# A change to a kernel

A Trainium2 kernel in Tile. Each change is traced through the code before it is run; then its result is given, and at the end why.

## The inputs

From the reference program:

~~~python
D_MODEL = 2048
BATCH = 1
SEQ = 256
DEPTH = 1
GRID_W = 64
CTX_LEN = 256
EPS = 1e-6
M_HEADS = 8
M_HEAD_DIM = 128
M_WIDTH = M_HEADS * M_HEAD_DIM
M_CHUNK = 128
CONV_K = 5
F_BIAS_LO = 3.0
F_BIAS_HI = 6.0
A_HEADS = 8
A_HALF_DIM = 64
A_V_DIM = 2 * A_HALF_DIM
A_WIDTH = A_HEADS * A_V_DIM
Q_BLOCK = 128
ROPE_BASE = 10000.0
P_HEADS = 8
N_KEYS = 128
N_EXPERTS = N_KEYS * N_KEYS
P_KEY_DIM = 256
P_TOPK = 16
TOKEN_BLOCK = 128
IN_SIZES = (M_WIDTH, M_WIDTH, M_WIDTH, M_WIDTH, 4 * M_HEADS, A_WIDTH, A_WIDTH, A_WIDTH, D_MODEL, D_MODEL)
P_IN = sum(IN_SIZES)
GATE_OFFSET = 4 * M_WIDTH
DEPTH_2 = 2
GLA_HEADS = 4
GLA_DK = D_MODEL // 16
GLA_DV = D_MODEL // 8
GLA_LOWRANK = 16
GLA_TAU = 16.0
GLA_CHUNK = 64
FOX_HEADS = 8
FOX_DH = D_MODEL // 16
FOX_W = FOX_HEADS * FOX_DH
FOX_BLOCK = 128
S5_WIDTH = D_MODEL
S5_GROUP_CH = 16
S5_GROUPS = S5_WIDTH // S5_GROUP_CH
S5_STATE = 64
N_EVEN = (DEPTH_2 + 1) // 2
N_ODD = DEPTH_2 // 2
AB_IN = sum(AB_SIZES)
def setup_inputs(seed=0):
    out = dict(first_inputs(seed))
    for name, value in second_inputs(seed + 1).items():
        if name != "x":
            out[name + "_2"] = value
    return out
def setup_inputs(seed=0):
    import zlib
    import numpy as np
    out = dict(_drawn_inputs(seed))
    spreads = {}
    factors = {'norm1_w': 8.0,
     'conv_b': 8.0,
     'm_norm_w': 8.0,
     'lambdas': 5.681,
     'a_norm_w': 8.0,
     'norm2_w': 8.0,
     'w_pq': 2.993,
     'expert_u': 3.36,
     'expert_v': 2.983,
     'ab_norm_g_2': 6.401,
     'gla_alpha_b_2': 37.712,
     'gla_head_g_2': 47.542,
     'fox_f_b_2': 5.645,
     'c_norm_g_2': 47.564,
     's5_lambda_re_2': 64.0,
     's5_lambda_im_2': 41.736,
     's5_log_step_2': 44.0,
     's5_b_re_2': 58.272,
     's5_b_im_2': 58.856,
     's5_c_re_2': 58.496,
     's5_c_im_2': 58.936,
     'glu_b_2': 64.0,
     'final_norm_g_2': 31.779}
    for name, (base, spread) in spreads.items():
        noise = np.random.default_rng([zlib.crc32(name.encode()), seed]).standard_normal(out[name].shape)
        drawn = base * np.exp(spread * noise) if base else spread * noise
        out[name] = jnp.asarray(drawn.astype(out[name].dtype))
    for name, factor in factors.items():
        out[name] = (out[name] * factor).astype(out[name].dtype)
    return out
~~~

## The kernel

This version passes the check below. Parts that the changes do not touch are left out, as marked.

~~~python
import math
from contextlib import ExitStack
from functools import partial
import concourse.bass as bass
import concourse.tile as tile
from concourse import mybir
from concourse._compat import with_exitstack
F32 = mybir.dt.float32
F32R = mybir.dt.float32r
BF16 = mybir.dt.bfloat16
I32 = mybir.dt.int32
U32 = mybir.dt.uint32
AF = mybir.ActivationFunctionType
OP = mybir.AluOpType
AX = mybir.AxisListType
PSUM = bass.MemoryType.PSUM
# ... lines 17 to 22 left out
DBG, DBGW = None, 0
def row_bcast(ap, n, offset=0, parts=128):
    return bass.AP(tensor=ap.tensor, offset=ap.offset + offset, ap=[[0, parts], [1, n]])
@with_exitstack
def body(ctx, tc, A, out):
    nc = tc.nc
    cst = ctx.enter_context(tc.tile_pool(name="cst", bufs=1))
    stm = ctx.enter_context(tc.tile_pool(name="stm", bufs=2))
    pg = ctx.enter_context(tc.tile_pool(name="pg", bufs=1))
    wk = ctx.enter_context(tc.tile_pool(name="wk", bufs=2))
    psm = ctx.enter_context(tc.tile_pool(name="psm", bufs=4, space=PSUM))
# ... lines 34 to 36 left out
    def page(name, shape, dt=F32):
        return pg.tile(shape, dt, name=name, tag="pg", bufs=NPG)
    def t2(shape, dt, name):
        return wk.tile(shape, dt, name=name, tag="t2", bufs=19)
    def mmb(name="mm"):
        return psm.tile([128, 512], F32, name=name, tag="mm", bufs=4)
    def smb(name="sm"):
        return pss.tile([128, 512], F32, name=name, tag="sm", bufs=4)
    def dbg(name, *aps):
# ... lines 46 to 48 left out
        for ap in aps:
            n = 1
            for s in ap.shape[1:]:
                n *= s
            dst = out[0:ap.shape[0], off:off + n]
            if len(ap.shape) == 3:
                dst = dst.rearrange("p (a b) -> p a b", a=ap.shape[1])
            if len(ap.shape) == 4:
                dst = dst.rearrange("p (a b c) -> p a b c", a=ap.shape[1], b=ap.shape[2])
# ... lines 58 to 60 left out
    def cload(name, shape, src=None, eng=None):
        t = cst.tile(shape, F32, name=name)
        (eng or nc.gpsimd).dma_start(out=t[:], in_=A[name] if src is None else src)
        return t
    cT = cload("cT", [128, 16, 2], eng=nc.sync)
    ident = cload("ident", [128, 128], eng=nc.sync)
# ... lines 67 to 71 left out
    def rstd_from(ss, n, name):
        shp = list(ss.shape)
# ... lines 74 to 89 left out
    def rstd4(ss):
        s1 = wk.tile([128, 2], F32, name="s1", tag="s1")
        nc.vector.tensor_reduce(out=s1[:], in_=ss[:], axis=AX.X, op=OP.add)
        return rstd_from(s1, 2048, "sqs")
    last_split, paced = [None], [False]
    def split(hi, lo, src):
        nc.scalar.copy(out=hi, in_=src)
        last_split[0] = nc.vector.tensor_tensor(out=lo, in0=src, in1=hi.bitcast(F32), op=OP.subtract)
    def due(then, X, at):
        todo = [then]
        def X_(k, i):
            if todo and k >= at:
                todo.pop()()
            return X(k, i)
# ... lines 104 to 107 left out
    bg, bg2, bg3, bg4, bg5 = [], [], [], [], []
    lanes = bg4, bg3, bg2, bg5, bg
    def pump(n=1):
        for lane in lanes:
            m = n
            while m > 0 and lane:
# ... lines 114 to 117 left out
                except StopIteration:
                    lane.pop(0)
    def flush():
        while any(lanes):
# ... lines 122 to 125 left out
    def wstream(src, K, cw=512, kr=4, rawp=None, beside=True, eng=None):
        for k4 in range(0, K, kr):
            raw = rawp("raw", [128, kr, cw]) if rawp else stm.tile([128, kr, cw], F32, name="raw", tag="raw", bufs=2)
            (eng or nc.sync).dma_start(out=raw[:], in_=src[:, k4:k4 + kr, :])
# ... lines 130 to 134 left out
                hi = stm.tile([128, kr // 4, cw], F32R, name="whi", tag="whi", bufs=NSP)
# ... lines 136 to 139 left out
    def tok_block(src, K, X, tiles):
        ps = [mmb() for _ in tiles]
        for k, wh, wl in wstream(src, K):
            for i, tt in enumerate(tiles):
                xh, xl = X(k, tt)
# ... lines 145 to 147 left out
            for i, tt in enumerate(tiles):
                nc.tensor.matmul(ps[i][:], lhsT=X(k, tt)[0], rhs=wl, start=False, stop=(k == K - 1))
        return ps
    def chan_mms(ps, k, wh, wl, XT, K, js_):
        def mms(w, x, j, i, start, stop):
            o = ps[i][j // 2][:, (j % 2) * 256:(j % 2) * 256 + 256]
            nc.tensor.matmul(o, lhsT=w[:, j * 128:(j + 1) * 128], rhs=x, start=start, stop=stop, skip_group_check=True)
# ... lines 155 to 162 left out
    def chan_block(src, K, XT, nparts):
        ps = [[mmb() for _ in range(2)] for _ in range(nparts)]
# ... lines 165 to 169 left out
    def token_row(r, name):
        ps = smb()
        for tt in range(2):
            nc.tensor.matmul(ps[:, tt * 128:tt * 128 + 128], lhsT=r[:, tt:tt + 1].to_broadcast([128, 128]), rhs=ident[:],
# ... lines 174 to 185 left out
    def chan_pages(name):
# ... lines 187 to 190 left out
        def tok(k, tt):
            s_ = slice(tt * 128, tt * 128 + 128)
            return hi[k // 8][:, k % 8, s_], lo[k // 8][:, k % 8, s_]
        return chan, tok
    def chan_part(xs, j, gcol, chan):
        for k2, ps in turned(xs, j):
            for k in range(2):
# ... lines 198 to 200 left out
                nc.vector.scalar_tensor_tensor(out=l_, in0=p_, scalar=gcol[:, kk:kk + 1], in1=h_.bitcast(F32),
                                               op0=OP.mult, op1=OP.subtract)
# ... lines 203 to 207 left out
    def x_norm():
# ... lines 209 to 211 left out
        for i in range(4):
# ... lines 213 to 219 left out
            nc.vector.tensor_reduce(out=ss1[:], in_=ss4[:], axis=AX.X, op=OP.add)
# ... lines 221 to 232 left out
    dr = ctx.enter_context(tc.tile_pool(name="dr", bufs=1, space=bass.MemoryType.DRAM))
    scr_z = dr.tile([2, 4, 64, 2, 64], F32, name="scr_z")
    scr_c = dr.tile([4, 128, 2048], F32, name="scr_c")
    scr_k = dr.tile([8, 32, 8, 128], F32, name="scr_k")
    scr_u = dr.tile([8, 128, 512], F32, name="scr_u")
    scr_y = dr.tile([8, 128, 512], F32, name="scr_y")
    r4 = cst.tile([128, 64], F32, name="r4")
    scr_p = dr.tile([128, 768], F32, name="scr_p")
    scr_r = dr.tile([128, 4, 2, 1024], F32, name="scr_r")
    def s5_prep():
# ... lines 243 to 245 left out
        def new():
            return sp[:, free.pop(), :]
# ... lines 248 to 255 left out
        def tt(o, a_, b_, op, eng=None):
            (eng or V).tensor_tensor(out=o, in0=a_, in1=b_, op=op)
# ... lines 258 to 304 left out
        def cmul(ore, oim, xr, xi, yr, yi):
# ... lines 306 to 309 left out
            tt(ore, a_, b_, OP.subtract)
            tt(oim, t_, n_, OP.add)
        lv = [(new(), new()) for _ in range(6)]
# ... lines 313 to 320 left out
        tt(r4[:], a_, a_, OP.mult)
        yield
        for hf in range(2):
# ... lines 324 to 326 left out
            for l in range(6):
                m = 1 << l
                for p0 in range(0, 32, 16 if l == 5 else 32):
                    ps_ = slice(p0, p0 + (16 if l == 5 else 32))
                    n = ps_.stop - p0
                    pr, pi = (v[:, hf * 32 + p0:hf * 32 + ps_.stop, None].to_broadcast([128, n, m]) for v in lv[l])
# ... lines 333 to 339 left out
                    tt(nr_, nr_, w0, OP.subtract)
# ... lines 341 to 343 left out
            for i, t in enumerate((Rre, Rim)):
                G.dma_start(out=scr_r[:, hf * 2:hf * 2 + 2, i, :], in_=t[:].rearrange("p (q a) b -> p q (a b)", q=2))
# ... lines 346 to 366 left out
        tt(ci, a_, b_, OP.subtract)
        tt(ci, ci, den, OP.mult)
        G.dma_start(out=scr_p[:, 0:640], in_=pw[:].rearrange("p a b c -> p (a b c)"))
        for i, c_ in enumerate((cr, ci)):
            G.dma_start(out=scr_p[:, 640 + i * 64:704 + i * 64], in_=c_)
        yield
    def s5_prep2():
# ... lines 374 to 380 left out
        def tt(o, a_, b_, op, eng=None):
            (eng or V).tensor_tensor(out=o, in0=a_, in1=b_, op=op)
        kt = page("kz", [32, 2, 4, 128])
        G.memset(kt[:], 0.0)
        bd = [t2([128, 2, 4, 2, 16], F32, "s5bd") for _ in range(2)]
# ... lines 386 to 392 left out
        def px(i, e):
            w = pw[:, i, 0:4, e * 4:e * 4 + 4]
            return w.rearrange("p j q -> p q j")[:, :, :, None].to_broadcast([128, 4, 4, 16])
        def cx(c_):
            return c_[:, :, None, :].to_broadcast([128, 4, 4, 16])
        def store(e):
            nc.sync.dma_start(out=scr_k[e // 2][:, (e % 2) * 4:(e % 2) * 4 + 4, :], in_=kt[:, e % 2])
        nxt = load(0)
        for _ in range(8):
# ... lines 402 to 404 left out
        def both(c_):
            return c_[:, None, :].to_broadcast([128, 4, 64])
        for i in range(2):
            tt(z[:, i], pw[:, i, 1:5, :], both(cr), OP.mult)
            tt(w[:, i], pw[:, 1 - i, 1:5, :], both(ci), OP.mult, G)
            tt(z[:, i], z[:, i], w[:, i], OP.add if i else OP.subtract)
        yield
        yield
        for i in range(2):
# ... lines 414 to 418 left out
            for gi in range(2):
                G.dma_start(out=scr_z[gi, :, :, i, :].rearrange("s p e -> p s e"), in_=zt[:, :, gi * 64:gi * 64 + 64])
            yield
        for e in range(16):
# ... lines 423 to 425 left out
            def bx(c_):
                return c_[:, e * 4:e * 4 + 4, None].to_broadcast([128, 4, 16])
# ... lines 428 to 431 left out
            for gi in range(2):
                gs = slice(gi * 64, gi * 64 + 64)
                tt(bd[par][gs, 0, :, gi, :], bb[gs, 0], bb[gs, 1], OP.subtract)
                tt(bd[par][gs, 1, :, gi, :], bb[gs, 2], bb[gs, 3], OP.add)
            ctab = t2([128, 4, 2, 4, 16], F32, "s5c")
            c0, c1 = ctab[:, :, 0], ctab[:, :, 1]
            wr, wi = t2([128, 4, 4, 16], F32, "s5w"), t2([128, 4, 4, 16], F32, "s5w")
            tt(wi[:], cx(bc[:, 3]), px(0, e), OP.mult, G)
            tt(c0, cx(bc[:, 2]), px(0, e), OP.mult)
            tt(wr[:], cx(bc[:, 3]), px(1, e), OP.mult)
            tt(c0, c0, wr[:], OP.subtract)
# ... lines 443 to 446 left out
            V.scalar_tensor_tensor(out=c1, in0=c1, scalar=-1.0, in1=wi[:], op0=OP.mult, op1=OP.subtract)
# ... lines 448 to 456 left out
            nc.sync.dma_start(out=scr_c[q][:, p0 * 128:p0 * 128 + 512], in_=ctab[:].rearrange("p a b c d -> p (a b c d)"))
            yield
        store(15)
    BLK = {n: i for i, n in enumerate(["qm", "km", "vm", "zm", "qa", "ka", "va", "ga", "ga2", "gb", "gb2"])}
# ... lines 461 to 467 left out
    def raw_first(name, shape):
        if len(firsts) < 2:
            firsts.append(0)
            return stm.tile(shape, F32, name="raw", tag="raw", bufs=2)
        return page(name, shape)
    def mod_block(b):
# ... lines 474 to 479 left out
        bg.append(mod_cols(b, mrow))
    def mod_cols(b, mrow):
# ... lines 482 to 485 left out
        nc.vector.tensor_tensor(out=modc[:, b], in0=p4[:, :, 0:2],
                                in1=bmod[:, b * 4:b * 4 + 4, None].to_broadcast([128, 4, 2]), op=OP.add)
# ... lines 488 to 490 left out
    def h_chunk(c):
        ks = slice(c * 4, c * 4 + 4)
        nc.vector.scalar_tensor_tensor(out=amod[:, ks, :], in0=modc[:, 4 + c], scalar=1.0,
                                       in1=nw1[:, ks, None].to_broadcast([128, 4, 2]), op0=OP.add, op1=OP.mult)
# ... lines 495 to 498 left out
        for kk in range(4 * c, 4 * c + 4):
            k = kk % 8
            for part in range(2):
# ... lines 502 to 506 left out
                nc.vector.tensor_tensor(out=hTl[i][:, k, :], in0=t[:, k, :], in1=hTh[i][:, k, :].bitcast(F32), op=OP.subtract)
            yield
    def H_tok(k, tt):
        i = (tt // 2) * 2 + k // 8
        s = slice((tt % 2) * 128, (tt % 2) * 128 + 128)
# ... lines 512 to 515 left out
    ps_ka = [[mmb() for _ in range(2)] for _ in range(2)]
    ps_qa = [[smb() for _ in range(2)]]
    ws_ka = wstream(wblk("ka", 0), 16, beside=False, eng=nc.gpsimd)
    ws_qa = wstream(wblk("qa", 0), 16, beside=False, eng=nc.gpsimd)
    def early(c):
# ... lines 521 to 525 left out
        for _ in range(LATE[c]):
# ... lines 527 to 539 left out
    bg.append(x_norm())
    rate[0] = XRATE
    for c in range(4):
# ... lines 543 to 547 left out
        bg.append(early(c))
# ... lines 549 to 558 left out
        raw = load(0)
# ... lines 560 to 572 left out
    def mod_end(v, j, acc):
        ps = smb()
        cs = slice(j * 512, j * 512 + 512)
# ... lines 576 to 584 left out
    def mod_narrow(v):
# ... lines 586 to 591 left out
        for n in range(64):
            if n < 62:
                raws.append(load(n + 2))
            raw = raws.pop(0)
# ... lines 596 to 631 left out
    bg.append(mod_vector(2))
    rate[0] = 0.75
    for half in range(2):
# ... lines 635 to 651 left out
    for half in range(2):
# ... lines 653 to 665 left out
    nc.vector.tensor_reduce(out=lsc[:, 0:2], in_=lj[:], axis=AX.X, op=OP.add)
    nc.scalar.activation(out=lsc[:, 0:2], in_=lsc[:, 0:2], func=AF.Exp)
    nlam = cst.tile([128, 1], F32, name="nlam")
    nc.vector.tensor_tensor(out=nlam[:], in0=lsc[:, 1:2], in1=lsc[:, 0:1], op=OP.subtract)
# ... lines 670 to 672 left out
    def attend():
        def probs(h, tt):
            e, rl = [], []
            for m in range(2):
                ms = slice(m * 64, m * 64 + 64)
# ... lines 678 to 681 left out
                nc.vector.tensor_reduce(out=mx[:, 0:1], in_=ps[:], axis=AX.X, op=OP.max)
# ... lines 683 to 722 left out
    def normed_turn(o, ss, factor, hi, lo, slow):
        rr = rstd_from(ss, 128, "hn")
        for _ in range(slow):
            yield
        for k2 in range(0, 10, 2):
# ... lines 728 to 734 left out
            for _ in range(slow):
                yield
    def to_chan(src, nk, hi, lo):
        for k2 in range(0, nk, 2):
# ... lines 739 to 745 left out
            nc.vector.tensor_tensor(out=l_, in0=p3, in1=h_.bitcast(F32), op=OP.subtract)
# ... lines 747 to 753 left out
    def conv(dst, ct, tmp, np_):
        acc = t2([128, 2, 256], F32, "cacc")
        a_, t_ = acc[:, 0:np_, :], tmp[:, 0:np_, :]
        nc.scalar.activation(out=a_, in_=t_, func=AF.Identity, scale=convw[:, ct, 2:3], bias=convb[:, ct:ct + 1])
        for j in (0, 1, 3, 4):
            d = j - 2
            lo_, hi_ = max(0, -d), 256 - max(0, d)
            nc.vector.scalar_tensor_tensor(out=a_[:, :, lo_:hi_], in0=t_[:, :, lo_ + d:hi_ + d],
                                           scalar=convw[:, ct, j:j + 1], in1=a_[:, :, lo_:hi_],
# ... lines 763 to 765 left out
    bg.append(attend())
    rate[0] = 2
    for half in range(2):
# ... lines 769 to 775 left out
    while bg:
# ... lines 777 to 782 left out
    bg.append(normed_turn(ydo, yss, lambda tt, h: anw[:], ydh[:], ydl[:], 4))
    rate[0] = 2.2
    for half in range(2):
# ... lines 786 to 801 left out
    for k in range(16):
        for part in range(2):
# ... lines 804 to 807 left out
            nc.tensor.matmul(o, lhsT=wh, rhs=xh, start=first, stop=False, skip_group_check=True)
            nc.tensor.matmul(o, lhsT=wh, rhs=xl, start=False, stop=False, skip_group_check=True)
            nc.tensor.matmul(o, lhsT=wl, rhs=xh, start=False, stop=last, skip_group_check=True)
# ... lines 811 to 814 left out
    def log_sigmoid(dst, x, shape, tag):
        ab = t2(shape, F32, tag + "a")
# ... lines 817 to 819 left out
        nc.vector.scalar_tensor_tensor(out=dst, in0=x, scalar=0.0, in1=ab[:], op0=OP.min, op1=OP.subtract)
# ... lines 821 to 837 left out
    nc.vector.tensor_tensor(out=rR[:], in0=rI[:], in1=rB[:], op=OP.subtract)
# ... lines 839 to 854 left out
    def mlstm(heads):
        for h in heads:
            pn = smb()
            for d in range(2):
                rrow = d * 32 + h
                nc.tensor.matmul(pn[:, d * 256:d * 256 + 256], lhsT=ident[0:64, rrow:rrow + 1].to_broadcast([64, 128]),
# ... lines 861 to 880 left out
            for sp in range(2):
# ... lines 882 to 887 left out
                for d in range(2):
                    if sp == 1:
                        rng = [(slice(0, 2), slice(0, 256), slice(2, 4))]
                    elif d == 0:
                        rng = [(slice(0, 1), slice(0, 256), slice(0, 1)), (slice(1, 2), slice(128, 256), slice(1, 2))]
                    else:
                        rng = [(slice(0, 1), slice(0, 128), slice(0, 1)), (slice(1, 2), slice(0, 256), slice(1, 2))]
# ... lines 895 to 898 left out
            for tt in range(2):
                po = smb()
                for d in range(2):
                    sts = [2, 3] + ([0, 1] if (d == 0) == (tt == 1) else [tt])
                    o = po[:, d * 256:d * 256 + 129]
                    for i, st in enumerate(sts):
# ... lines 905 to 916 left out
    for half in range(2):
# ... lines 918 to 924 left out
        bg.append(mlstm(range(half * 4, half * 4 + 4)))
# ... lines 926 to 929 left out
    for half in range(2):
        bb = brow("zm", half)
        ps = tok_block(wblk("zm", half), 16, H_tok, range(2))
        cs = slice(half * 512, half * 512 + 512)
# ... lines 934 to 944 left out
    bg.append(normed_turn(hm, hss, lambda tt, h: zs[h // 4, tt][:, (h % 4) * 128:(h % 4) * 128 + 128], ymh[:], yml[:], 2))
    rate[0] = 1
    def gate_block(nm, j, X):
        bb = brow(nm, j)
        ps = tok_block(A["w_in"][BLK[nm] * 2 + j], 16, X, range(2))
        tiles = []
# ... lines 951 to 964 left out
    for j in range(4):
# ... lines 966 to 969 left out
        if j == 0:
            flush()
            bg.append(mod_vector(3))
# ... lines 973 to 986 left out
    def M_tok(k, tt):
        s = slice(tt * 128, tt * 128 + 128)
# ... lines 989 to 1002 left out
    bg.append(mod_vector(5))
    rate[0] = 0.36
    for j in range(4):
        cs = slice(j * 512, j * 512 + 512)
# ... lines 1007 to 1023 left out
    def h2_part(kk):
# ... lines 1025 to 1028 left out
        if kk % 3 < 2:
            nc.vector.scalar_tensor_tensor(out=l_, in0=t, scalar=s2c[:, kk:kk + 1], in1=h_.bitcast(F32),
                                           op0=OP.add, op1=OP.subtract)
        else:
            nc.gpsimd.tensor_scalar(out=t, in0=t, scalar1=s2c[:, kk:kk + 1], scalar2=None, op0=OP.add)
            nc.gpsimd.tensor_tensor(out=l_, in0=t, in1=h_.bitcast(F32), op=OP.subtract)
    def H2_chan(k, i):
        while len(h2_done) < min(16, k + 4):
# ... lines 1037 to 1079 left out
    def u_unit(n):
# ... lines 1081 to 1083 left out
        for r in range(2):
            for k, uh, ul in wstream(A["u_t"][2 * n + r], 16, 128, 16):
                o = ps[:, r * 256:r * 256 + 256]
                xh, xl = h2h[k // 8][:, k % 8, :], h2l[k // 8][:, k % 8, :]
                nc.tensor.matmul(o, lhsT=uh, rhs=xh, start=(k == 0 and r == 0), stop=False, skip_group_check=True)
                nc.tensor.matmul(o, lhsT=uh, rhs=xl, start=False, stop=False, skip_group_check=True)
                late.append((k, ul, xh))
                if k % 4 == 3:
                    for k_, w_, x_ in late:
                        nc.tensor.matmul(o, lhsT=w_, rhs=x_, start=False, stop=(k_ == 15 and r == 1), skip_group_check=True)
# ... lines 1094 to 1096 left out
    slot = cst.tile([128, 2, 256], BF16, name="slot")
    gpart = cst.tile([128, 3, 256], BF16, name="gpart")
    def choose():
        for tt in range(2):
# ... lines 1101 to 1103 left out
            nc.gpsimd.tensor_tensor(out=cand[:], in0=v1[:, tt, :, 0, :, None].to_broadcast([128, 8, 16, 16]),
                                    in1=v1[:, tt, :, 1, None, :].to_broadcast([128, 8, 16, 16]), op=OP.add)
# ... lines 1106 to 1113 left out
            for p in range(2):
# ... lines 1115 to 1122 left out
                for h in range(8):
                    nc.vector.tensor_tensor(out=oh[:, h], in0=pf[:, h, :, None].to_broadcast([128, 16, 16]),
                                            in1=iof[:, None, :].to_broadcast([128, 16, 16]), op=OP.is_equal)
                nc.gpsimd.tensor_tensor(out=oh[:], in0=oh[:], in1=i1f[:, :, p, None, :].to_broadcast([128, 8, 16, 16]), op=OP.mult)
                yield
                sl = t2([128, 8, 16], F32, "sl")
                nc.vector.tensor_reduce(out=sl[:], in_=oh[:], axis=AX.X, op=OP.add)
# ... lines 1130 to 1132 left out
            nc.vector.tensor_tensor(out=g[:], in0=tsc[:], in1=tsc[:, :, 0:1].to_broadcast([128, 8, 16]), op=OP.subtract)
            nc.scalar.activation(out=g[:], in_=g[:], func=AF.Exp)
            sm = wk.tile([128, 8], F32, name="sm8", tag="sm8")
            nc.vector.tensor_reduce(out=sm[:], in_=g[:], axis=AX.X, op=OP.add)
            nc.vector.reciprocal(out=sm[:], in_=sm[:])
            nc.vector.tensor_tensor(out=g[:], in0=g[:], in1=sm[:, :, None].to_broadcast([128, 8, 16]), op=OP.mult)
            ps = smb()
            for i, src in enumerate((sel[0], sel[1], g)):
                transpose(ps[:, i * 128:i * 128 + 128], src[:].rearrange("p a b -> p (a b)"))
            ts_ = slice(tt * 128, tt * 128 + 128)
# ... lines 1143 to 1145 left out
            for i in range(3):
                nc.vector.tensor_copy(out=gpart[:, i, ts_], in_=rest[:])
                if i < 2:
                    nc.vector.tensor_tensor(out=rest[:], in0=rest[:], in1=gpart[:, i, ts_], op=OP.subtract)
            yield
    def scatter(half, G):
        G += [page(f"G{i}", [128, 8, 256]) for i in range(8)]
        def one_hots(tb):
            oh2 = t2([128, 8, 128], BF16, "oh2")
            nc.vector.tensor_tensor(out=oh2[:], in0=iot[:, None, :].to_broadcast([128, 8, 128]),
                                    in1=slot[:, 1, tb:tb + 8, None].to_broadcast([128, 8, 128]), op=OP.is_equal)
            e1 = t2([128, 8, 64], BF16, "e1")
            nc.vector.tensor_tensor(out=e1[:], in0=iot[:, None, half * 64:half * 64 + 64].to_broadcast([128, 8, 64]),
                                    in1=slot[:, 0, tb:tb + 8, None].to_broadcast([128, 8, 64]), op=OP.is_equal)
            oh1 = [t2([128, 8, 64], BF16, "oh1") for _ in range(3)]
            for i in range(3):
                nc.gpsimd.tensor_tensor(out=oh1[i][:], in0=e1[:],
                                        in1=gpart[:, i, tb:tb + 8, None].to_broadcast([128, 8, 64]), op=OP.mult)
            return oh2, oh1
        while bg2:
# ... lines 1166 to 1181 left out
    class Half:
# ... lines 1183 to 1197 left out
        def rest(self, n):
            wl = t2([128, 2, 256], F32R, "wl_")
            nc.vector.tensor_tensor(out=wl[:], in0=self.a.pop(n)[:], in1=self.w[n][0][:].bitcast(F32), op=OP.subtract)
# ... lines 1201 to 1215 left out
        def run(self, done, after):
            self.ps = [[mmb() for _ in range(4)], [smb() for _ in range(4)]]
            for n in range(31):
# ... lines 1219 to 1223 left out
                for r in range(2):
                    pump()
                    raw = self.raw(n, r, stm.tile([128, 2048], F32, name="raw", tag="raw", bufs=2))
                    for b in range(4):
                        bs = slice(b * 512, b * 512 + 512)
                        vh = stm.tile([128, 512], F32R, name="whi", tag="whi", bufs=NSP)
# ... lines 1230 to 1236 left out
                        if n >= 29 and b % 2 == 1:
                            bs = slice((n - 29) * 1024 + (b // 2) * 512, (n - 29) * 1024 + (b // 2) * 512 + 512)
                            split(tail[r][1][:, bs], tail[r][2][:, bs], tail[r][0][:, bs])
            flush()
            for b in range(4):
                bs = slice(b * 512, b * 512 + 512)
# ... lines 1243 to 1249 left out
    def first_half():
        for _ in range(4):
# ... lines 1252 to 1257 left out
        for _ in range(4):
            yield
        for tt in range(2):
            for b in range(4):
                cs = slice(b * 512, b * 512 + 512)
# ... lines 1263 to 1269 left out
    bg.append(scatter(0, G0))
# ... lines 1271 to 1280 left out
    bg.append(s5_prep())
    v0.run(lambda ps, tt, b: nc.scalar.copy(out=acc[tt][:, b * 512:b * 512 + 512], in_=ps[:]), lambda b: None)
    paced[0] = False
    bg.append(scatter(1, G1))
# ... lines 1285 to 1290 left out
    bg.append(first_half())
    ss, sw = sums4("fn1"), sums4("fn2")
    xw, A_chan, A_tok = [], None, None
    def x2_end(ps, tt, b):
        if b == 0:
            xw.append(page(f"xw{tt}", [128, 2048]))
        cs = slice(b * 512, b * 512 + 512)
# ... lines 1298 to 1316 left out
    ABK = {n: i for i, n in enumerate(["gq", "gk", "fq0", "fq1", "fk0", "fk1", "gv0", "gv1", "fv0", "fv1",
                                       "gg0", "gg1", "fg0", "fg1"])}
    sv = wk.tile([128, 2], F32, name="sv", tag="sv")
    nc.vector.tensor_reduce(out=sv[:], in_=ss[:], axis=AX.X, op=OP.add)
    s2 = wk.tile([128, 2], F32, name="s2", tag="s2")
    nc.vector.tensor_reduce(out=s2[:], in_=sw[:], axis=AX.X, op=OP.add)
# ... lines 1323 to 1327 left out
    def chan_out(src, K, X, dst, scale=1.0):
        ps = chan_block(src, K, X, 1)[0]
        for i in range(2):
            nc.vector.scalar_tensor_tensor(out=dst[:, 2 * i:2 * i + 2, :], in0=ps[i][:].rearrange("p (a b) -> p a b", a=2),
                                           scalar=scale, in1=R[:, None, :].to_broadcast([128, 2, 256]),
# ... lines 1333 to 1335 left out
    def tok_out(nm, dst, X):
        for half in range(2):
            ps = tok_block(abw(f"{nm}{half}"), 16, X, range(2))
# ... lines 1339 to 1341 left out
    bg.append(s5_prep2())
# ... lines 1343 to 1383 left out
    for i in range(2):
# ... lines 1385 to 1389 left out
        nc.vector.tensor_tensor(out=gx[:, 2 * i:2 * i + 2, :], in0=ps[:].rearrange("p (a b) -> p a b", a=2),
                                in1=alb[:, 2 * i:2 * i + 2, None].to_broadcast([128, 2, 256]), op=OP.add)
# ... lines 1392 to 1395 left out
    nc.vector.scalar_tensor_tensor(out=gx[:], in0=gx[:], scalar=0.0, in1=gab[:], op0=OP.min, op1=OP.subtract)
# ... lines 1397 to 1417 left out
    for l in range(9):
        m = 1 << l
        if l < 8:
# ... lines 1421 to 1424 left out
            ref = bv[:, :, 0, m - 1:m].to_broadcast([128, n_, m])
            if l < 7:
                nc.vector.tensor_tensor(out=Ev[:, :, 1, :], in0=bv[:, :, 1, :], in1=ref, op=OP.subtract)
            else:
                nc.vector.tensor_copy(out=Ev[:, :, 1, :], in_=bv[:, :, 1, :])
            nc.vector.tensor_tensor(out=Ev[:, :, 0, :], in0=ref, in1=bv[:, :, 0, :], op=OP.subtract)
# ... lines 1431 to 1439 left out
        for tt in range(2 if l != 7 else 1):
            ps = smb()
            for h in range(4):
                ls = slice(tt * 128, tt * 128 + 128)
                rs_ = ls if l != 7 else slice(128, 256)
                nc.tensor.matmul(ps[:, h * 128:h * 128 + 128], lhsT=L[:, h, ls], rhs=R[:, h, rs_], start=True, stop=True)
            p3 = ps[:].rearrange("p (a b) -> p a b", a=4)
            if l == 7:
                nc.scalar.copy(out=AT7[:], in_=p3)
            else:
                mi = l if l < 7 else 7
                nc.vector.copy_predicated(out=AT[tt][:], mask=lvm[:, mi, None, :].bitcast(U32).to_broadcast([128, 4, 128]),
                                          data=p3)
    mix = [page(f"mix{tt}", [128, 2048]) for tt in range(2)]
    for tt in range(2):
        for hp in range(2):
            po = smb()
            for j in range(2):
                h = hp * 2 + j
                o = po[:, j * 256:j * 256 + 256]
                if tt == 1:
                    nc.tensor.matmul(o, lhsT=AT7[:, h, :], rhs=gv[:, 0, h * 256:h * 256 + 256], start=True, stop=False)
                nc.tensor.matmul(o, lhsT=AT[tt][:, h, :], rhs=gv[:, tt, h * 256:h * 256 + 256], start=(tt == 0), stop=True)
            nc.scalar.copy(out=mix[tt][:, hp * 512:hp * 512 + 512], in_=po[:])
    if dbg("gla", mix[0][:, 0:1024], mix[1][:, 0:1024]):
        return
    cneg = t2([128, 128], F32, "cneg")
    nc.gpsimd.dma_start(out=cneg[:], in_=A["cneg"])
    for h in range(8):
        for tt in range(2):
            n_ = 128 + tt * 128
            ts_ = slice(tt * 128, tt * 128 + 128)
            ps = smb()
            o = ps[:, 0:n_]
            nc.tensor.matmul(o, lhsT=fq[:, h, ts_], rhs=fk[:, h, 0:n_], start=True, stop=False)
            nc.tensor.matmul(o, lhsT=identS[:, 32 + h:33 + h].to_broadcast([64, 128]), rhs=frow[:, 0:n_],
                             start=False, stop=False)
            nc.tensor.matmul(ps[:, n_ - 128:n_], lhsT=ident[:], rhs=cneg[:], start=False, stop=True)
            mx = wk.tile([128, 4], F32, name="mx", tag="mx", bufs=4)
            nc.vector.tensor_reduce(out=mx[:, 0:1], in_=o, axis=AX.X, op=OP.max)
            nc.vector.tensor_scalar(out=mx[:, 1:2], in0=mx[:, 0:1], scalar1=-(128.0 ** -0.5), scalar2=None, op0=OP.mult)
            e = t2([128, 256], F32, "efox")
            nc.scalar.activation(out=e[:, 0:n_], in_=o, func=AF.Exp, scale=128.0 ** -0.5, bias=mx[:, 1:2],
                                 accum_out=mx[:, 2:3])
            nc.vector.reciprocal(out=mx[:, 3:4], in_=mx[:, 2:3])
            for st in range(tt + 1):
                transpose(ps[:, 256 + st * 128:256 + st * 128 + 128], e[:, st * 128:st * 128 + 128])
            eT = t2([128, 256], F32, "eT")
            nc.vector.tensor_copy(out=eT[:, 0:n_], in_=ps[:, 256:256 + n_])
            po = smb()
            for st in range(tt + 1):
                nc.tensor.matmul(po[:, 0:128], lhsT=eT[:, st * 128:st * 128 + 128], rhs=fv[:, st, h * 128:h * 128 + 128],
                                 start=(st == 0), stop=(st == tt))
            nc.scalar.activation(out=mix[tt][:, 1024 + h * 128:1024 + h * 128 + 128], in_=po[:, 0:128], func=AF.Copy,
                                 scale=mx[:, 3:4])
    ghg = page("ghg", [128, 1024])
    nc.gpsimd.dma_start(out=ghg[:], in_=row_bcast(A["gla_head_g"], 1024))
    ssg = wk.tile([128, 2, 4], F32, name="ssg", tag="ssg")
    for tt in range(2):
        sq = page("gsq", [128, 4, 256])
        o4 = mix[tt][:, 0:1024].rearrange("p (a b) -> p a b", a=4)
        nc.vector.tensor_tensor(out=sq[:], in0=o4, in1=o4, op=OP.mult)
        nc.vector.tensor_reduce(out=ssg[:, tt, :], in_=sq[:], axis=AX.X, op=OP.add)
    rg = rstd_from(ssg, 256, "glan")
    for tt in range(2):
        for h in range(4):
            cs = slice(h * 256, h * 256 + 256)
            nc.vector.scalar_tensor_tensor(out=mix[tt][:, cs], in0=mix[tt][:, cs], scalar=rg[:, tt, h:h + 1],
                                           in1=ghg[:, cs], op0=OP.mult, op1=OP.mult)
    mxh = [page(f"mxh{i}", [128, 8, 256], F32R) for i in range(2)]
    mxl = [page(f"mxl{i}", [128, 8, 256], F32R) for i in range(2)]
    def mix_turn(k0):
        to_chan(lambda k, tt: mix[tt][:, (k0 + k) * 128:(k0 + k) * 128 + 128], 4,
                lambda k: mxh[k0 // 8][:, k0 % 8 + k:k0 % 8 + k + 2, :], lambda k: mxl[k0 // 8][:, k0 % 8 + k:k0 % 8 + k + 2, :])
    for n, nm in enumerate(("gg0", "gg1", "fg0", "fg1")):
        ps = tok_block(abw(nm), 16, due(partial(mix_turn, n * 4 - 4), A_tok, 5) if n else A_tok, range(2))
        for tt in range(2):
            gt = t2([128, 512], F32, "gate")
            nc.scalar.activation(out=gt[:], in_=ps[tt][:], func=AF.Silu, scale=r12[:, tt:tt + 1])
            cs = slice(n * 512, n * 512 + 512)
            nc.vector.tensor_tensor(out=mix[tt][:, cs], in0=mix[tt][:, cs], in1=gt[:], op=OP.mult)
# ... lines 1521 to 1529 stand in the diff
            nc.gpsimd.dma_start(out=t[0][:].rearrange("p a b c -> p (a b c)"),
                                in_=bass.AP(tensor=scr_z.tensor, offset=scr_z.offset + o, ap=[[8192, 8], [0, 16], [1, 512]]))
            for gi in range(2):
                bt = A["s5bt"][gi]
                nc.gpsimd.dma_start(out=t[1][gi * 64:gi * 64 + 64].rearrange("p a b c -> p (a b c)"),
# ... lines 1535 to 1547 stand in the diff
                nxt = load(n + 1)
            w = t2([128, 4, 2, 64], F32, "vch")
            nc.gpsimd.tensor_tensor(out=w[:], in0=z[:, :, ::-1, :], in1=b_[:, :, 1:2, :].to_broadcast([128, 4, 2, 64]), op=OP.mult)
            yield
            yield
# ... lines 1553 to 1581 stand in the diff
    C_chan, _ = chan_pages("cn")
    ss = sums4("sc")
    for j in range(4):
        cs = slice(j * 512, j * 512 + 512)
        ps = tok_block(A["ab_w_out"][j], 16, X_tok if j else due(partial(mix_turn, 12), X_tok, 6), range(2))
        if j:
            chan_part(x3, j - 1, cng, C_chan)
        for tt in range(2):
            nc.vector.tensor_tensor(out=x3[tt][:, cs], in0=ps[tt][:], in1=x3[tt][:, cs], op=OP.add)
            sq_part(ss, x3, tt, j)
    if dbg("ab", x3[0][:], x3[1][:]):
        return
    R = token_row(rstd4(ss), "Rc")
    Rsc = R[:].rearrange("p (c s) -> p s c", s=4)
    chan_part(x3, 3, cng, C_chan)
    s5d = cload("s5d", [128, 16])
    glub = cload("glub", [128, 16])
    up = [page(f"up{i}", [128, 8, 256]) for i in range(2)]
    V = nc.vector
    ut, zs = {}, {}
    def s5_u(h):
        su = scr_u[h]
        nc.scalar.dma_start(out=bass.AP(tensor=su.tensor, offset=su.offset, ap=[[64, 128], [8192, 8], [1, 64]]),
                            in_=up[h // 4][:, (h % 4) * 2:(h % 4) * 2 + 2, :].rearrange("p b (s t) -> p (b s) t", t=64))
        yield
        U = t2([128, 8, 64], F32, "U")
        nc.sync.dma_start(out=U[:].rearrange("p a b -> p (a b)"), in_=su)
        yield
        yield
        ut[h] = U
    def s5_in(h):
# ... lines 1613 to 1627 stand in the diff
            tn, tm = t2([128, 512], F32, "Wn"), t2([128, 512], F32, "Wm")
            V.tensor_tensor(out=tn[:], in0=pg_[i][:], in1=Rr, op=OP.mult)
            V.tensor_tensor(out=tm[:], in0=pg_[1 - i][:], in1=Ri, op=OP.mult)
            V.tensor_tensor(out=W[i][:], in0=tn[:], in1=tm[:], op=OP.subtract if i else OP.add)
            yield
        rm = r4m[:].rearrange("p a b -> p (a b)")
        for i in range(2):
            V.tensor_tensor_scan(out=W[i][:], data0=rm, data1=W[i][:], initial=0.0, op0=OP.mult, op1=OP.add)
        yield
        bg5.append(s5_turn(h, U, X, W, Rr, Ri))
    def s5_turn(h, U, X, W, Rr, Ri):
        t = [[t2([128, 512], F32, "Wx") for _ in range(2)] for _ in range(2)]
        for i in range(2):
            nc.gpsimd.tensor_tensor(out=t[i][1][:], in0=W[1 - i][:], in1=Ri, op=OP.mult)
            V.tensor_tensor(out=t[i][0][:], in0=W[i][:], in1=Rr, op=OP.mult)
            yield
        yield
        for i in range(2):
            V.tensor_tensor(out=X[:, i].rearrange("p a b -> p (a b)"), in0=t[i][0][:], in1=t[i][1][:],
                            op=OP.add if i else OP.subtract)
            yield
        bg2.append(s5_out(h, U, X))
    def s5_out(h, U, X):
        sy = scr_y[h]
# ... lines 1652 to 1676 stand in the diff
        yield
        yb = t2([128, 2, 256], F32, "yb")
        nc.sync.dma_start(out=yb[:].rearrange("p b (s t) -> p (b s) t", t=64),
                          in_=bass.AP(tensor=sy.tensor, offset=sy.offset, ap=[[64, 128], [8192, 8], [1, 64]]))
        yield
        yield
        yield
        ub = up[h // 4][:, (h % 4) * 2:(h % 4) * 2 + 2, :]
        for b_ in range(2):
            ys = yb[:, b_, :].rearrange("p (s t) -> p s t", s=4)
            nc.vector.scalar_tensor_tensor(out=ys, in0=ub[:, b_, :].rearrange("p (s t) -> p s t", s=4)[:, ::-1, :],
                                           scalar=s5d[:, h * 2 + b_:h * 2 + b_ + 1], in1=ys, op0=OP.mult, op1=OP.add)
        nc.scalar.activation(out=ub, in_=yb[:], func=AF.Gelu_apprx_tanh)
        yield
        zs[h] = True
    for h in range(2, 8):
        bg3.append(s5_v(h))
    rate[0] = 2
    for q in range(4):
        ps = chan_block(A["c_w_in"][q], 16, C_chan, 1)[0]
        for i in range(2):
            for j in range(2):
                b = q * 4 + i * 2 + j
                nc.vector.tensor_tensor(out=up[b // 8][:, b % 8, :].rearrange("p (s c) -> p s c", s=4)[:, ::-1, :],
                                        in0=ps[i][:, j * 256:j * 256 + 256].rearrange("p (c s) -> p s c", s=4),
                                        in1=Rsc, op=OP.mult)
        for h in range(q * 2, q * 2 + 2):
            bg4.append(s5_u(h))
            bg.append(s5_in(h))
    gate = [page(f"gate{i}", [128, 8, 256]) for i in range(2)]
    for q in range(4):
        ps = chan_block(A["c_w_in"][4 + q], 16, C_chan, 1)[0]
        for i in range(2):
            for j in range(2):
                b = q * 4 + i * 2 + j
                t = t2([128, 256], F32, "gsc")
                nc.vector.tensor_tensor(out=t[:].rearrange("p (s c) -> p s c", s=4),
                                        in0=ps[i][:, j * 256:j * 256 + 256].rearrange("p (c s) -> p s c", s=4),
                                        in1=Rsc, op=OP.mult)
                nc.scalar.activation(out=gate[b // 8][:, b % 8, :], in_=t[:], func=AF.Silu)
    while len(zs) < 6:
        pump()
    zh = [page(f"zh{i}", [128, 8, 256], F32R) for i in range(2)]
    zl = [page(f"zl{i}", [128, 8, 256], F32R) for i in range(2)]
    zdone = []
    def Z_chan(k, i):
        h = k // 2
        while len(zdone) <= h:
            if len(zdone) in zs:
                g = len(zdone)
                g_ = slice((g % 4) * 2, (g % 4) * 2 + 2)
                split(zh[g // 4][:, g_, :], zl[g // 4][:, g_, :], up[g // 4][:, g_, :])
                nc.gpsimd.tensor_tensor(out=gate[g // 4][:, g_, :], in0=gate[g // 4][:, g_, :], in1=up[g // 4][:, g_, :], op=OP.mult)
                zdone.append(g)
            else:
                pump()
        return zh[k // 8][:, k % 8, :], zl[k // 8][:, k % 8, :]
    oh_ = [page(f"oh{i}", [128, 8, 256], F32R) for i in range(2)]
    ol_ = [page(f"ol{i}", [128, 8, 256], F32R) for i in range(2)]
    for q in range(4):
        ps = chan_block(A["glu_w"][q], 16, Z_chan, 1)[0]
        for i in range(2):
            for j in range(2):
                b = q * 4 + i * 2 + j
                t = t2([128, 256], F32, "glu")
                nc.scalar.activation(out=t[:], in_=ps[i][:, j * 256:j * 256 + 256], func=AF.Sigmoid, bias=glub[:, b:b + 1])
                nc.vector.tensor_tensor(out=t[:], in0=t[:], in1=gate[b // 8][:, b % 8, :], op=OP.mult)
                oh, ol = (o[b // 8][:, b % 8, :].rearrange("p (c s) -> p s c", s=4) for o in (oh_, ol_))
                split(oh, ol, t[:].rearrange("p (s c) -> p s c", s=4))
    def O_tok(k, tt):
        s_ = slice(tt * 128, tt * 128 + 128)
        return oh_[k // 8][:, k % 8, s_], ol_[k // 8][:, k % 8, s_]
    ss = sums4("fin")
    fg = page("fg_", [128, 2048])
    nc.gpsimd.dma_start(out=fg[:], in_=row_bcast(A["final_g"], 2048))
    y = [page(f"y{tt}", [128, 2048]) for tt in range(2)]
    for j in range(4):
        cs = slice(j * 512, j * 512 + 512)
        ps = tok_block(A["c_w_out"][j], 16, O_tok, range(2))
        for tt in range(2):
# ... lines 1757 to 1762 left out
    for b in range(2):
        cs = slice(b * 1024, b * 1024 + 1024)
        nc.vector.tensor_scalar(out=y[0][:, cs], in0=y[0][:, cs], scalar1=rf[:, 0:1], scalar2=None, op0=OP.mult)
        nc.scalar.activation(out=y[1][:, cs], in_=y[1][:, cs], func=AF.Copy, scale=rf[:, 1:2])
        for tt, eng in ((0, nc.sync), (1, nc.scalar)):
            eng.dma_start(out=out[tt * 128:tt * 128 + 128, cs], in_=y[tt][:, cs])
_ORDER = ["qm", "km", "vm", "zm", "gm", "qa", "ka", "va", "ga", "gb"]
_SIZES = [1024, 1024, 1024, 1024, 32, 1024, 1024, 1024, 2048, 2048]
def _layout(inp):
# ... lines 1772 to 1776 left out
    def blk(w):
        k, n = w.shape
# ... lines 1779 to 1791 left out
    off = dict(zip(_ORDER, np.cumsum([0] + _SIZES)[:-1].tolist()))
    size = dict(zip(_ORDER, _SIZES))
# ... lines 1794 to 1855 left out
    def pairs(v):
        v = v.reshape((8, 2, 8) + v.shape[1:])
        return v.transpose((1, 3, 0, 2) + tuple(range(4, v.ndim))).reshape((128, 64) + v.shape[4:])
# ... lines 1859 to 1893 left out
def kernel(**inputs):
# ... lines 1895 to 1901 left out
    for name, a in _layout(inputs).items():
        arrays[f"in_{name}_dram"] = a
        args[name] = nc.dram_tensor(f"in_{name}_dram", a.shape, _mybir.dt.float32, kind="ExternalInput").ap()
    shape = (256, 2048) if DBG is None else (128, DBGW)
    out = nc.dram_tensor("out_0_dram", shape, _mybir.dt.float32, kind="ExternalOutput").ap()
# ... lines 1907 to 1911 left out
~~~

## The check

Each version is built for the chip and then run in the instruction-level simulator with its race detector on. The run must end, and the outputs must be finite and agree with the reference within bounds. A version can fail by a data race, a semaphore race, a deadlock, NaN or inf, wrong values, a read of memory that it has not written, or a refusal by the build. The simulator fills memory that was never written with NaN and refuses most reads of bytes that still belong to an earlier tile. Tile gives a tile its slot at its first write; tiles of one tag take their slots in the order in which the code first writes them, while other ready work may be reordered; a deadlock over slots is found when the kernel is built.

## Change 1, to the kernel above

~~~diff
--- before.py
+++ after.py
@@ -1521,9 +1521,14 @@
     def X_tok(k, tt):
         s_ = slice(tt * 128, tt * 128 + 128)
         return mxh[k // 8][:, k % 8, s_], mxl[k // 8][:, k % 8, s_]
-    tab, tabX, tab_out = {}, {}, {}
+    tab, tab_in, tab_out, taken = {}, {}, {}, set()
+    pair = slice(0, 64), slice(64, 128)
+    def s5_zero(t):
+        for gi in range(2):
+            nc.gpsimd.memset(t[(pair[gi],) + (slice(None),) * (len(t.shape) - 2) + (pair[1 - gi],)], 0.0)
     def s5_v(h):
-        q, hh = h // 2, h % 2
+        while h - 2 not in taken and h >= 2:
+            yield
         def load(n):
             t = t2([128, 4, 2, 64], F32, "zch"), t2([128, 4, 2, 64], F32, "bch")
             o = (h * 8 + n * 4) * 128
@@ -1535,13 +1540,8 @@
                                     in_=bass.AP(tensor=bt.tensor, offset=bt.offset + o, ap=[[0, 4], [8192, 16], [1, 512]]))
             return t
         nxt = load(0)
-        if hh == 0:
-            tabX[q] = page("vt", [128, 16, 2, 64]), page("Rt", [128, 2, 1024]), page("X", [128, 2, 2, 8, 64])
-            nc.gpsimd.dma_start(out=tabX[q][1][:], in_=scr_r[:, q])
-        vt, Rt, X = tabX[q]
-        r4m = t2([128, 8, 64], F32, "r4m")
-        nc.gpsimd.tensor_copy(out=r4m[:], in_=r4[:, h * 8:h * 8 + 8, None].to_broadcast([128, 8, 64]))
-        nc.gpsimd.memset(r4m[:, :, 0:1], 0.0)
+        vt = page("vt", [128, 8, 2, 128])
+        s5_zero(vt)
         for n in range(2):
             z, b_ = nxt
             if n < 1:
@@ -1553,29 +1553,37 @@
             yield
             nc.vector.tensor_tensor(out=z[:], in0=z[:], in1=b_[:, :, 0:1, :].to_broadcast([128, 4, 2, 64]), op=OP.mult)
             for i in range(2):
-                nc.vector.tensor_tensor(out=vt[:, hh * 8 + n * 4:hh * 8 + n * 4 + 4, i, :], in0=z[:, :, i, :], in1=w[:, :, i, :],
-                                        op=OP.add if i else OP.subtract)
-            yield
-            yield
-        tab[h] = vt[:, hh * 8:hh * 8 + 8], Rt[:, :, hh * 512:hh * 512 + 512], r4m, X[:, hh]
-    def s5_load_out(q):
-        ct = page("ct", [128, 16, 2, 64])
-        Tm = [t2([128, 8, 64], F32, "Tm") for _ in range(2)]
-        for hh in range(2):
-            for gi in range(2):
-                sk = scr_k[q * 2 + hh]
-                nc.gpsimd.dma_start(out=Tm[hh][gi * 64:gi * 64 + 64].rearrange("p a b -> p (a b)"),
-                                    in_=bass.AP(tensor=sk.tensor, offset=sk.offset + gi * 16384 + 16,
-                                                ap=[[16, 4], [128, 128], [1, 64]]))
-        nc.gpsimd.dma_start(out=ct[:].rearrange("p a b c -> p (a b c)"), in_=scr_c[q])
-        for hh in range(2):
-            tab_out[q * 2 + hh] = Tm[hh], ct[:, hh * 8:hh * 8 + 8]
+                for gs, eng in zip(pair, (nc.vector, nc.gpsimd)):
+                    eng.tensor_tensor(out=vt[gs, n * 4:n * 4 + 4, i, gs], in0=z[gs, :, i, :], in1=w[gs, :, i, :],
+                                      op=OP.add if i else OP.subtract)
+            yield
+            yield
+        tab[h] = vt
+    def s5_load_out(h):
+        q, hh = h // 2, h % 2
+        RX = page("RX", [128, 4, 512])
+        nc.gpsimd.dma_start(out=RX[:, 0:2], in_=scr_r[:, q, :, hh * 512:hh * 512 + 512])
+        r4m = t2([128, 8, 64], F32, "r4m")
+        nc.gpsimd.tensor_copy(out=r4m[:], in_=r4[:, h * 8:h * 8 + 8, None].to_broadcast([128, 8, 64]))
+        nc.gpsimd.memset(r4m[:, :, 0:1], 0.0)
+        ct = page("ct", [128, 8, 2, 128])
+        Tm = t2([128, 8, 64], F32, "Tm")
+        sk = scr_k[h]
+        s5_zero(ct)
+        for gi, gs in enumerate(pair):
+            nc.gpsimd.dma_start(out=Tm[gs].rearrange("p a b -> p (a b)"),
+                                in_=bass.AP(tensor=sk.tensor, offset=sk.offset + gi * 16384 + 16,
+                                            ap=[[16, 4], [128, 128], [1, 64]]))
+            c0 = hh * 1024
+            nc.gpsimd.dma_start(out=ct[gs, :, :, gs], in_=scr_c[q][gs, c0:c0 + 1024].rearrange("p (a b c) -> p a b c", a=8, b=2))
+        tab_in[h] = RX[:, 0:2], r4m, RX[:, 2:4].rearrange("p a (b c) -> p a b c", b=8)
+        tab_out[h] = Tm, ct
         yield
     flush()
     rate[0] = 0
-    bg.append(s5_v(0))
-    bg.append(s5_v(1))
-    bg.append(s5_load_out(0))
+    for h in range(2):
+        bg.append(s5_v(h))
+        bg.append(s5_load_out(h))
     rate[0] = 0.75
     x3 = x2
     cng = cload("cng", [128, 16])
@@ -1613,15 +1621,14 @@
         while h not in ut or h not in tab or h not in tab_out:
             yield
         U = ut.pop(h)
-        vt, Rt, r4m, X = tab.pop(h)
+        vt, (Rt, r4m, X) = tab.pop(h), tab_in.pop(h)
         pg_ = [smb() for _ in range(2)]
         for p in range(8):
             for i in range(2):
-                for gi in range(2):
-                    gs = slice(gi * 64, gi * 64 + 64)
-                    nc.tensor.matmul(pg_[i][gs, p * 64:p * 64 + 64], lhsT=vt[gs, p, i, :], rhs=U[gs, p, :], start=True, stop=True)
+                nc.tensor.matmul(pg_[i][:, p * 64:p * 64 + 64], lhsT=vt[:, p, i, :], rhs=U[:, p, :], start=True, stop=True)
             if p % 2 == 1:
                 yield
+        taken.add(h)
         Rr, Ri = Rt[:, 0], Rt[:, 1]
         W = [t2([128, 512], F32, f"W{i}") for i in range(2)]
         for i in range(2):
@@ -1652,25 +1659,23 @@
         Tm, ct = tab_out.pop(h)
         yield
         py = smb()
-        half = [slice(gi * 64, gi * 64 + 64) for gi in range(2)]
         for p in range(8):
-            for gs in half:
+            for gs in pair:
                 nc.tensor.matmul(py[gs, p * 64:p * 64 + 64], lhsT=Tm[gs, p, :], rhs=U[gs, p, :], start=(p == 0), stop=False,
                                  skip_group_check=True)
             if p % 4 == 3:
                 yield
         for p in range(8):
             for k in range(2):
-                for gs in half:
-                    nc.tensor.matmul(py[gs, p * 64 + 1:p * 64 + 64], lhsT=ct[gs, p, k, :], rhs=X[gs, k, p, 0:63], start=False,
-                                     stop=(p == 7 and k == 1), skip_group_check=True)
+                nc.tensor.matmul(py[:, p * 64 + 1:p * 64 + 64], lhsT=ct[:, p, k, :], rhs=X[:, k, p, 0:63], start=False,
+                                 stop=(p == 7 and k == 1), skip_group_check=True)
             if p % 2 == 1:
                 yield
         ysb = t2([128, 512], F32, "ysb")
         nc.scalar.copy(out=ysb[:], in_=py[:])
         nc.scalar.dma_start(out=sy, in_=ysb[:])
-        if h % 2 and h < 7:
-            bg3.insert(0, s5_load_out(h // 2 + 1))
+        if h < 6:
+            bg3.insert(0, s5_load_out(h + 2))
         bg4.append(s5_y(h))
     def s5_y(h):
         sy = scr_y[h]
~~~

### Trace

1. Hunks in order.
   - `tabX` goes. `tab_in`, `taken`, `pair` and `s5_zero` arrive; `s5_zero` is a Pool memset.
   - `s5_v(h)` yields until `h - 2` is in `taken`.
   - The shared pages `vt`, `Rt`, `X` per q become one `vt` page [128,8,2,128] per head, zeroed off the diagonal.
   - The last add of `s5_v` is split over Vector and Pool.
   - `s5_load_out` works per head: an `RX` page [128,4,512], `r4m`, a `ct` page [128,8,2,128], and `Tm`.
   - The start of the lane queues v(0), out(0), v(1), out(1).
   - `s5_in` uses K=128 matmuls into `pg_`. `s5_out` uses K=128 matmuls for `ct`. The next load is inserted per head, `if h < 6`.

2. Page sizes. `vt` is 8·2·128 = 2048 floats, or 8 KiB per partition. `RX` is 4·512 = 2048 floats, and `ct` is 2048 floats. Other pages are [128,2048], so the slot size does not grow. `Tm` and `r4m` are 512 floats each, as before.

3. Does `s5_zero` cover exactly what the other writers leave? `len(t.shape) - 2` is 2, so the index is `t[pair[gi], :, :, pair[1 - gi]]`. For gi=0 this is rows 0..63, columns 64..127; for gi=1 it is rows 64..127, columns 0..63. The diagonal blocks of `vt` come from `out=vt[gs, n * 4:n * 4 + 4, i, gs]` with n=0,1 and i=0,1, which fills p 0..7. Those of `ct` come from the DMA into `ct[gs, :, :, gs]`. Together all 128×2048 elements are written, so no NaN meets a zero weight.

4. The split add. Each input, such as `z[gs, :, i, :]`, is [64,4,64], and the output is the same shape on the same partitions. Pool touches SBUF only. For gi=1 Pool reads `z`, which Vector wrote, and `w`, which Pool wrote on the same partitions. These are plain tile accesses, so the dependency tracking adds the waits. Both Vector inputs start at partition 0, so the differing-quadrant hang that the Trainium skill describes under "VectorE: DVE Perf Modes" is not met.

5. Values in `pg_`. The new matmul computes sum over k of `vt[k,p,i,m]·U[k,p,:]`. For m in 0..63 only k in 0..63 contributes, which is the old half product; the upper half behaves likewise. Each has `start=True, stop=True` on columns p·64..p·64+63, and nothing accumulates. Clearing the bank's bits at p=1 leaves the data of p=0, as "PSUM — Partial Sum Buffer" states for `first_mm`. This closes with equal values.

6. Values in `py`. The `Tm` products stay in halves with `start=(p == 0)`. At p=0 gs 0 clears quadrants 0,1 and gs 1 clears quadrants 2,3. Trips p=1..7 find clear bits on their columns and overwrite. After p=7 all 512 columns have bits set in all four quadrants. The `ct` matmul over 128 partitions with `start=False` then adds on columns p·64+1..p·64+63. First trip: columns 1..63; middle p=4: 257..319; last p=7: 449..511.
   Could the whole-array matmul overtake the last `Tm` half in that bank? The skill's TensorE page says MATMULs start and complete in program order, and the full-height matmul uses every row group, including those of both halves. The halves are diagonal tiles in separate quadrants, unchanged.

7. The `ct` load. The source `scr_c[q][gs, c0:c0 + 1024]` with a=8, b=2 leaves c=64. The old page was flat (16,2,64), and `hh*8` starts at float hh·1024, which equals `c0`. Destination shape [64,8,2,64] matches, and partitions are stepped by dim 0 only. `scr_r[:, q, :, hh * 512:hh * 512 + 512]` is [128,2,512] into `RX[:, 0:2]`, the same floats as the old `Rt` slice.

8. `X` is `RX[:, 2:4]` viewed as [128,2,8,64]. `s5_turn` writes `X[:, i]` for i=0,1, both whole. `s5_out` reads `X[:, k, p, 0:63]` and is queued by `bg2.append(s5_out(h, U, X))` after those writes. Slot life covers both parts of `RX`.

9. Do the generators stall for ever? `s5_v(0)` and `s5_v(1)` pass, since `h >= 2` is false. `s5_in(0)` needs `ut[0]`, `tab[0]`, `tab_out[0]`; the first four entries of `bg` precede it. It then does `taken.add(0)`, which frees `s5_v(2)` in `bg3`. `s5_out(0)` inserts load_out(2) ahead of whatever stands in `bg3`. It runs in `bg2`, so no running `bg3` generator is displaced mid-call. Last case: `s5_out(5)` inserts load_out(7), and `taken.add(5)` frees `s5_v(7)`. `h < 6` yields 2..7, the full set. `tab_in[h]` is set before `tab_out[h]`, so `tab_in.pop(h)` finds it.

10. Could page slots deadlock? `NPG` is not printed, so no total against it can be formed. `vt(h+2)` is written only after the last read of `vt(h)` is in the code, and `RX`, `ct` of h+2 only after those of h. So at most two of each kind, 6 pages, have uses still to come. The old lane let `s5_v(2)` to `s5_v(7)` run on unguarded, taking three pages per q for up to three further q while q=0's four were in use. At the start the new need is 6 against 4. With x3 2, `mxh`/`mxl` 4 and the first half of the C pages 2, that is 14; the second C half is first written by `chan_part(x3, 2, ...)`, after the last `X_tok` block. At `Z_chan`: x3 2, `up` 2, `gate` 2, `zh`/`zl` 4 and at most 6 gives 16, with `vt` pages probably already released. The printed old code could reach more in the gate phase (x3 2, C 4, `up` 2, `gate` 2, plus several q). No cycle is shown, but the number stays unseen.

11. The t2 tag, 19 slots. At the start `r4m` and `Tm` for two heads give 4, as before. Later `r4m` is held for at most two heads, where the old lane could hold more. `U` tiles may wait a little longer if `s5_in` waits on `tab[h]`, but each `s5_v` is short and overlaps the previous head's `s5_in`. This suspicion weakens rather than vanishes.

12. Leftover names. `half` in `s5_out` and `tabX` have no remaining printed reader. `q`, dropped from `s5_v`, is not used by `load`, whose offset is `(h * 8 + n * 4) * 128`.

13. Weighing. No certain fault was met. The riskiest new access is the K=128 read of `vt` and `ct`, closed by `s5_zero(vt)` and `s5_zero(ct)` together with the diagonal writes. What remains is slot pressure on the page tag, bounded by `while h - 2 not in taken and h >= 2` for `vt` and by the insertion of the next load in `s5_out` for `RX` and `ct`. The forecast is a pass, with a slot deadlock as the main alternative.

Verdict before the run: it passes the check (chance of passing: 77 in 100).

### Result

The version passed the check.

## Why change 1 passed

A near version deadlocked:

~~~text
DeadlockException: Deadlock detected!
Tile up0_35201 (needed by I-35528, InstTensorTensor from kernel.py::1701) is waiting for a slot of tag 'pg' of pool 'pg' (bufs=16); all of that tag's slots are held by RX_34326, RX_34699, RX_35213, RX_35409, cnh0_34291, cnh1_34292, cnl0_34293, cnl1_34294, ct_34658, ct_35061, vt_34325, vt_34698, vt_35212, vt_35408, x1_0_9905, x1_1_9907.
Tile mm_35937 (needed by I-35948, InstMatmult from kernel.py::154) is waiting for a slot of tag 'mm' (without tag= or offset=, a tile's tag is its name) of pool 'psm' (bufs=4); all of that tag's slots are held by mm_35203, mm_35204, mm_35532, mm_35533.
[cut]
~~~

From that version to this one (the hunks that bear on the fault; 2 others are left out):

~~~diff
--- before.py
+++ after.py
@@ -1522,5 +1522,5 @@
         s_ = slice(tt * 128, tt * 128 + 128)
         return mxh[k // 8][:, k % 8, s_], mxl[k // 8][:, k % 8, s_]
-    tab, tab_out = {}, {}
+    tab, tab_in, tab_out, taken = {}, {}, {}, set()
     pair = slice(0, 64), slice(64, 128)
     def s5_zero(t):
@@ -1528,5 +1528,6 @@
             nc.gpsimd.memset(t[(pair[gi],) + (slice(None),) * (len(t.shape) - 2) + (pair[1 - gi],)], 0.0)
     def s5_v(h):
-        q, hh = h // 2, h % 2
+        while h - 2 not in taken and h >= 2:
+            yield
         def load(n):
             t = t2([128, 4, 2, 64], F32, "zch"), t2([128, 4, 2, 64], F32, "bch")
@@ -1540,10 +1541,6 @@
             return t
         nxt = load(0)
-        vt, RX = page("vt", [128, 8, 2, 128]), page("RX", [128, 4, 512])
-        nc.gpsimd.dma_start(out=RX[:, 0:2], in_=scr_r[:, q, :, hh * 512:hh * 512 + 512])
+        vt = page("vt", [128, 8, 2, 128])
         s5_zero(vt)
-        r4m = t2([128, 8, 64], F32, "r4m")
-        nc.gpsimd.tensor_copy(out=r4m[:], in_=r4[:, h * 8:h * 8 + 8, None].to_broadcast([128, 8, 64]))
-        nc.gpsimd.memset(r4m[:, :, 0:1], 0.0)
         for n in range(2):
             z, b_ = nxt
@@ -1562,18 +1559,23 @@
             yield
             yield
-        tab[h] = vt, RX[:, 0:2], r4m, RX[:, 2:4].rearrange("p a (b c) -> p a b c", b=8)
+        tab[h] = vt
     def s5_load_out(h):
+        q, hh = h // 2, h % 2
+        RX = page("RX", [128, 4, 512])
+        nc.gpsimd.dma_start(out=RX[:, 0:2], in_=scr_r[:, q, :, hh * 512:hh * 512 + 512])
+        r4m = t2([128, 8, 64], F32, "r4m")
+        nc.gpsimd.tensor_copy(out=r4m[:], in_=r4[:, h * 8:h * 8 + 8, None].to_broadcast([128, 8, 64]))
+        nc.gpsimd.memset(r4m[:, :, 0:1], 0.0)
         ct = page("ct", [128, 8, 2, 128])
-        Tm = [t2([128, 4, 128], F32, "Tm") for _ in range(2)]
+        Tm = t2([128, 8, 64], F32, "Tm")
         sk = scr_k[h]
-        for t in (ct, *Tm):
-            s5_zero(t)
+        s5_zero(ct)
         for gi, gs in enumerate(pair):
-            for i in range(2):
-                nc.gpsimd.dma_start(out=Tm[i][gs, :, gs],
-                                    in_=bass.AP(tensor=sk.tensor, offset=sk.offset + gi * 16384 + i * 512 + 16,
-                                                ap=[[16, 4], [1024, 16], [128, 4], [1, 64]]))
-            c0 = (h % 2) * 1024
-            nc.gpsimd.dma_start(out=ct[gs, :, :, gs], in_=scr_c[h // 2][gs, c0:c0 + 1024].rearrange("p (a b c) -> p a b c", a=8, b=2))
+            nc.gpsimd.dma_start(out=Tm[gs].rearrange("p a b -> p (a b)"),
+                                in_=bass.AP(tensor=sk.tensor, offset=sk.offset + gi * 16384 + 16,
+                                            ap=[[16, 4], [128, 128], [1, 64]]))
+            c0 = hh * 1024
+            nc.gpsimd.dma_start(out=ct[gs, :, :, gs], in_=scr_c[q][gs, c0:c0 + 1024].rearrange("p (a b c) -> p a b c", a=8, b=2))
+        tab_in[h] = RX[:, 0:2], r4m, RX[:, 2:4].rearrange("p a (b c) -> p a b c", b=8)
         tab_out[h] = Tm, ct
         yield
@@ -1627,4 +1629,5 @@
             if p % 2 == 1:
                 yield
+        taken.add(h)
         Rr, Ri = Rt[:, 0], Rt[:, 1]
         W = [t2([128, 512], F32, f"W{i}") for i in range(2)]
~~~

The easiest place to break was the `pg` tag. The message gives its 16 slots, and this version fits them because of `while h - 2 not in taken and h >= 2:`, with `taken.add(h)` standing after the last read of `vt`, and because `RX` is no longer written by `s5_v`.

In the near version `s5_v` had no guard and itself wrote `vt` and `RX`. Heads 2 and 3 ran ahead in `bg3`, and the message lists the holders: four `vt`, four `RX`, two `ct`, four `cnh`/`cnl` and two `x1`, 16 in all. `up0` then found no slot. The early tables could be freed only after `s5_in`, which needs `ut`, and `s5_u` fills that from `up`, so the cycle closes. The rule (the code and the message) is that pages taken ahead and freed only by work behind a page still to be taken must leave a slot for that page.

Now `s5_v(2)` waits for head 0's matmuls, hence for `up`, and `RX` moved to `s5_load_out`, which for heads 2 to 7 is queued only by `s5_out`. Before `up` the count is 2 + 4 + 6 = 12; `up` makes 14 and `gate` 16, exactly full. Guard and move were not run separately. The `mm` line is likely a consequence. The values hold because `s5_zero` fills the off-diagonal blocks.

The trace in hindsight. The forecast was right. Step 10 decided it: two of each kind, 6 pages, `vt` bounded by the guard, `RX` and `ct` by `s5_out` queueing the next `s5_load_out`.

One overstatement in step 10: "for up to three further q while q=0's four were in use". That is 13 pages, plus `x3` 2 and C pages 4, or 19 against 16 slots; the passing kernel cannot have held them together; lane pace probably limited it. The remark that the old code "could reach more in the gate phase" overstates in the same way: `x3`, C, `up` and `gate` take 10, which leaves 6 of the 16 slots for the tables.

Step 10 also left the new version's tightest C phase uncounted: 2 + 4 + 2 + 2 + 6 = 16. Its "`vt` pages probably already released" was a guess, and with `NPG` unprinted it had no total to set its counts against; the message prints bufs=16.

The pass settles the slot doubts of steps 10 and 11 for the build. It settles nothing about the chip for the split Vector and Pool add in step 4.

To carry over. When background generators take pages of a shared tag, count the holders at each foreground first write, and check that a generator running ahead cannot fill the remaining slots with pages that are freed only after that write.
